# Expert value stream of the PEER stage: whole-row loads into three 8 KB slots, four high-part slots, two decode gather slots, and a later load of the second LN2 parameter row

A Trainium2 kernel in raw Bass, reviewed for correctness before it was run.

## The reference

~~~python
import math, functools
import jax, jax.numpy as jnp
from jax import lax
import numpy as np
D_MODEL = 2048
BATCH = 1
SEQ = 256
DEPTH = 1
DEC_BATCH = 8
DEC_SEQ = 8
PAST_LEN = 2048
PAGE_SIZE = 128
ATT_HEADS = 8
HEAD_DIM = 128
D_ATT = ATT_HEADS * HEAD_DIM
D_CONV = D_MODEL - D_ATT
CONV_WIDTH = 3
DIL_PAIRS = ((128, 1), (512, 4), (2048, 16))
ATT_WINDOW = max(w for w, _ in DIL_PAIRS)
BAND_BLOCK = 128
ROPE_THETA = 10000.0
PEER_HEADS = 8
N_SUBKEYS = 128
N_EXPERTS = N_SUBKEYS * N_SUBKEYS
PEER_KEY_DIM = 256
PEER_TOPK = 16
PEER_TOKEN_BLOCK = 128
PLE_DIM = 256
DEEPNORM_ALPHA = (2.0 * DEPTH) ** 0.25
DEEPNORM_BETA = (8.0 * DEPTH) ** -0.25
LN_EPS = 1e-5
kernel_name = "hymba_dilated_conv_peer_decoder_step"
def layer_norm(x, g, b):
    xf = x.astype(jnp.float32)
    mu = jnp.mean(xf, -1, keepdims=True)
    var = jnp.mean(jnp.square(xf - mu), -1, keepdims=True)
    return ((xf - mu) * lax.rsqrt(var + LN_EPS) * g + b).astype(x.dtype)
def rope(x, pos):
    half = HEAD_DIM // 2
    inv = ROPE_THETA ** (-jnp.arange(half, dtype=jnp.float32) / half)
    ang = pos.astype(jnp.float32)[:, None] * inv[None, :]
    cos = jnp.cos(ang)[None, :, None, :]
    sin = jnp.sin(ang)[None, :, None, :]
    xf = x.astype(jnp.float32)
    x1, x2 = xf[..., :half], xf[..., half:]
    return jnp.concatenate([x1 * cos - x2 * sin, x2 * cos + x1 * sin], -1).astype(x.dtype)
def split_projection(x, w_in):
    h = jnp.einsum('btd,de->bte', x, w_in)
    q, k, v, u, gb, gc = jnp.split(
        h, [D_ATT, 2 * D_ATT, 3 * D_ATT, 3 * D_ATT + D_CONV, 3 * D_ATT + 2 * D_CONV], axis=-1)
    B, T = x.shape[:2]
    heads = lambda a: a.reshape(B, T, ATT_HEADS, HEAD_DIM)
    return heads(q), heads(k), heads(v), gc * u, gb
def short_conv(z_ext, conv_w, T):
    return sum(conv_w[j] * z_ext[:, j:j + T] for j in range(CONV_WIDTH))
def dilated_branch_prompt(q, k, v, sub_w, d):
    B, T, H, Dh = q.shape
    L = T // d
    nb = -(-L // BAND_BLOCK)
    Lp = nb * BAND_BLOCK
    G = B * d
    def to_sub(a):
        return a.reshape(B, L, d, H, Dh).transpose(0, 2, 1, 3, 4).reshape(G, L, H, Dh)
    qs = jnp.pad(to_sub(q), ((0, 0), (0, Lp - L), (0, 0), (0, 0))).reshape(G, nb, BAND_BLOCK, H, Dh)
    def band_keys(a):
        a = jnp.pad(to_sub(a), ((0, 0), (BAND_BLOCK, Lp - L), (0, 0), (0, 0)))
        a = a.reshape(G, nb + 1, BAND_BLOCK, H, Dh)
        return jnp.concatenate([a[:, :-1], a[:, 1:]], axis=2)
    ks, vs = band_keys(k), band_keys(v)
    s = jnp.einsum('gnqhd,gnkhd->gnqhk', qs, ks,
                   preferred_element_type=jnp.float32) * (HEAD_DIM ** -0.5)
    qi = jnp.arange(BAND_BLOCK)[:, None]
    kj = jnp.arange(2 * BAND_BLOCK)[None, :]
    dist = BAND_BLOCK + qi - kj
    kpos = (jnp.arange(nb)[:, None] - 1) * BAND_BLOCK + jnp.arange(2 * BAND_BLOCK)[None, :]
    valid = ((dist >= 0) & (dist <= sub_w))[None] & (kpos >= 0)[:, None, :]
    s = jnp.where(valid[None, :, :, None, :], s, -jnp.inf)
    m = jnp.max(s, axis=-1)
    p = jnp.exp(s - m[..., None])
    l = jnp.sum(p, axis=-1)
    acc = jnp.einsum('gnqhk,gnkhd->gnqhd', p, vs.astype(jnp.float32))
    def from_sub(a):
        tail = a.shape[3:]
        a = a.reshape((B, d, Lp) + tail)[:, :, :L]
        return jnp.moveaxis(a, 1, 2).reshape((B, T) + tail)
    return from_sub(acc), from_sub(m), from_sub(l)
def dilated_branch_sample(q, k_all, v_all, sub_w, d):
    S = q.shape[1]
    n_buf = k_all.shape[1] - S
    idx = n_buf + jnp.arange(S)[:, None] - d * jnp.arange(sub_w + 1)[None, :]
    valid = idx >= 0
    idx = jnp.maximum(idx, 0)
    kg = k_all[:, idx]
    vg = v_all[:, idx]
    s = jnp.einsum('bshd,bsjhd->bshj', q, kg,
                   preferred_element_type=jnp.float32) * (HEAD_DIM ** -0.5)
    s = jnp.where(valid[None, :, None, :], s, -jnp.inf)
    m = jnp.max(s, axis=-1)
    p = jnp.exp(s - m[..., None])
    l = jnp.sum(p, axis=-1)
    acc = jnp.einsum('bshj,bsjhd->bshd', p, vg.astype(jnp.float32))
    return acc, m, l
def combine_branches(parts):
    big_m = functools.reduce(jnp.maximum, [m for _, m, _ in parts])
    num = sum(jnp.exp(m - big_m)[..., None] * acc for acc, m, _ in parts)
    den = sum(jnp.exp(m - big_m) * l for _, m, l in parts)
    return num / den[..., None]
def peer_ffn(x, w_q, sub_keys, u_tab, v_tab):
    B, T, D = x.shape
    N = B * T
    xf = x.reshape(N, D)
    q = jnp.einsum('nd,de->ne', xf, w_q).reshape(N, PEER_HEADS, 2, PEER_KEY_DIM // 2)
    sc = jnp.einsum('nhpc,pkc->nhpk', q, sub_keys, preferred_element_type=jnp.float32)
    s_top, i_top = lax.top_k(sc, PEER_TOPK)
    cand = s_top[:, :, 0, :, None] + s_top[:, :, 1, None, :]
    c_top, c_idx = lax.top_k(cand.reshape(N, PEER_HEADS, PEER_TOPK * PEER_TOPK), PEER_TOPK)
    e1 = jnp.take_along_axis(i_top[:, :, 0], c_idx // PEER_TOPK, axis=-1)
    e2 = jnp.take_along_axis(i_top[:, :, 1], c_idx % PEER_TOPK, axis=-1)
    experts = (e1 * N_SUBKEYS + e2).reshape(N, PEER_HEADS * PEER_TOPK)
    gates = jax.nn.softmax(c_top, axis=-1).reshape(N, PEER_HEADS * PEER_TOPK)
    n_blk = -(-N // PEER_TOKEN_BLOCK)
    pad = n_blk * PEER_TOKEN_BLOCK - N
    xb = jnp.pad(xf, ((0, pad), (0, 0))).reshape(n_blk, PEER_TOKEN_BLOCK, D)
    eb = jnp.pad(experts, ((0, pad), (0, 0))).reshape(n_blk, PEER_TOKEN_BLOCK, -1)
    gb = jnp.pad(gates, ((0, pad), (0, 0))).reshape(n_blk, PEER_TOKEN_BLOCK, -1)
    def block(args):
        xt, et, gt = args
        u = u_tab[et]
        h = jnp.einsum('nd,nkd->nk', xt, u, preferred_element_type=jnp.float32)
        a = (gt * jax.nn.gelu(h, approximate=False)).astype(v_tab.dtype)
        return jnp.einsum('nk,nkd->nd', a, v_tab[et])
    y = lax.map(block, (xb, eb, gb))
    return y.reshape(-1, D)[:N].reshape(B, T, D).astype(x.dtype)
def layer_tail(h, att, conv, p_i, w_out, ln1_g, ln1_b, peer_wq, peer_subkeys, peer_u, peer_v,
               ln2_g, ln2_b, ple_gate, ple_proj):
    B, T, _ = h.shape
    mixed = jnp.concatenate([att.reshape(B, T, D_ATT).astype(h.dtype), conv], axis=-1)
    mixed = jnp.einsum('bte,ed->btd', mixed, w_out)
    h = layer_norm(DEEPNORM_ALPHA * h + mixed, ln1_g, ln1_b)
    h = layer_norm(DEEPNORM_ALPHA * h + peer_ffn(h, peer_wq, peer_subkeys, peer_u, peer_v), ln2_g, ln2_b)
    gate = jax.nn.sigmoid(jnp.einsum('btd,de->bte', h, ple_gate))
    return h + gate * jnp.einsum('btp,pd->btd', p_i, ple_proj)
def setup_inputs(seed: int = 0) -> dict:
    key = jax.random.key(seed)
    ks = jax.random.split(key, 24)
    nrm = lambda k, shape, s: jax.random.normal(k, shape, jnp.float32) * s
    n_buf = min(ATT_WINDOW, PAST_LEN)
    d_in = 3 * D_ATT + 3 * D_CONV
    return {
        "x_prompt": nrm(ks[0], (BATCH, SEQ, D_MODEL), 1.0),
        "x_sample": nrm(ks[1], (DEC_BATCH, DEC_SEQ, D_MODEL), 1.0),
        "state_attn_k": nrm(ks[2], (DEPTH, DEC_BATCH, n_buf, ATT_HEADS, HEAD_DIM), 1.0),
        "state_attn_v": nrm(ks[3], (DEPTH, DEC_BATCH, n_buf, ATT_HEADS, HEAD_DIM), 1.0),
        "state_conv": nrm(ks[4], (DEPTH, DEC_BATCH, CONV_WIDTH - 1, D_CONV), 1.0),
        "p_prompt": nrm(ks[5], (DEPTH, BATCH, SEQ, PLE_DIM), 1.0),
        "p_sample": nrm(ks[6], (DEPTH, DEC_BATCH, DEC_SEQ, PLE_DIM), 1.0),
        "w_in": nrm(ks[7], (DEPTH, D_MODEL, d_in), D_MODEL ** -0.5),
        "w_conv": nrm(ks[8], (DEPTH, CONV_WIDTH, D_CONV), CONV_WIDTH ** -0.5),
        "w_out": nrm(ks[9], (DEPTH, D_MODEL, D_MODEL), D_MODEL ** -0.5 * DEEPNORM_BETA),
        "ln1_g": 1.0 + nrm(ks[10], (DEPTH, D_MODEL), 0.01),
        "ln1_b": nrm(ks[11], (DEPTH, D_MODEL), 0.01),
        "peer_wq": nrm(ks[12], (DEPTH, D_MODEL, PEER_HEADS * PEER_KEY_DIM), D_MODEL ** -0.5),
        "peer_subkeys": nrm(ks[13], (DEPTH, 2, N_SUBKEYS, PEER_KEY_DIM // 2), (PEER_KEY_DIM // 2) ** -0.5),
        "peer_u": nrm(ks[14], (DEPTH, N_EXPERTS, D_MODEL), D_MODEL ** -0.5),
        "peer_v": nrm(ks[15], (DEPTH, N_EXPERTS, D_MODEL), DEEPNORM_BETA),
        "ln2_g": 1.0 + nrm(ks[16], (DEPTH, D_MODEL), 0.01),
        "ln2_b": nrm(ks[17], (DEPTH, D_MODEL), 0.01),
        "ple_gate": nrm(ks[18], (DEPTH, D_MODEL, D_MODEL), D_MODEL ** -0.5),
        "ple_proj": nrm(ks[19], (DEPTH, PLE_DIM, D_MODEL), PLE_DIM ** -0.5),
    }
def reference(x_prompt, x_sample, state_attn_k, state_attn_v, state_conv, p_prompt, p_sample,
              w_in, w_conv, w_out, ln1_g, ln1_b, peer_wq, peer_subkeys, peer_u, peer_v,
              ln2_g, ln2_b, ple_gate, ple_proj):
    t_p = x_prompt.shape[1]
    t_s = x_sample.shape[1]
    pos_p = jnp.arange(t_p)
    pos_s = PAST_LEN + jnp.arange(t_s)
    h_p, h_s = x_prompt, x_sample
    kp, vp, cp, ksl, vsl, csl = [], [], [], [], [], []
    for i in range(DEPTH):
        tail = (w_out[i], ln1_g[i], ln1_b[i], peer_wq[i], peer_subkeys[i], peer_u[i], peer_v[i],
                ln2_g[i], ln2_b[i], ple_gate[i], ple_proj[i])
        q, k, v, z, gb = split_projection(h_p, w_in[i])
        q, k = rope(q, pos_p), rope(k, pos_p)
        att = combine_branches([dilated_branch_prompt(q, k, v, w // d, d) for w, d in DIL_PAIRS])
        z_ext = jnp.pad(z, ((0, 0), (CONV_WIDTH - 1, 0), (0, 0)))
        conv = gb * short_conv(z_ext, w_conv[i], t_p)
        keep_p = min(ATT_WINDOW, t_p)
        kp.append(k[:, t_p - keep_p:])
        vp.append(v[:, t_p - keep_p:])
        cp.append(z_ext[:, -(CONV_WIDTH - 1):])
        h_p = layer_tail(h_p, att, conv, p_prompt[i], *tail)
        q, k, v, z, gb = split_projection(h_s, w_in[i])
        q, k = rope(q, pos_s), rope(k, pos_s)
        k_all = jnp.concatenate([state_attn_k[i].astype(k.dtype), k], axis=1)
        v_all = jnp.concatenate([state_attn_v[i].astype(v.dtype), v], axis=1)
        att = combine_branches([dilated_branch_sample(q, k_all, v_all, w // d, d) for w, d in DIL_PAIRS])
        z_ext = jnp.concatenate([state_conv[i].astype(z.dtype), z], axis=1)
        conv = gb * short_conv(z_ext, w_conv[i], t_s)
        n_all = k_all.shape[1]
        keep_s = min(ATT_WINDOW, n_all)
        ksl.append(k_all[:, n_all - keep_s:])
        vsl.append(v_all[:, n_all - keep_s:])
        csl.append(z_ext[:, -(CONV_WIDTH - 1):])
        h_s = layer_tail(h_s, att, conv, p_sample[i], *tail)
    y_prompt, y_sample = h_p, h_s
    new_k_prompt, new_v_prompt, new_conv_prompt = jnp.stack(kp), jnp.stack(vp), jnp.stack(cp)
    new_k_sample, new_v_sample, new_conv_sample = jnp.stack(ksl), jnp.stack(vsl), jnp.stack(csl)
    return (y_prompt, y_sample, new_k_prompt, new_v_prompt, new_conv_prompt,
            new_k_sample, new_v_sample, new_conv_sample)
_drawn_inputs = setup_inputs
def setup_inputs(seed=0):
    import zlib
    import numpy as np
    out = dict(_drawn_inputs(seed))
    spreads = {}
    factors = {}
    for name, (base, spread) in spreads.items():
        noise = np.random.default_rng([zlib.crc32(name.encode()), seed]).standard_normal(out[name].shape)
        drawn = base * np.exp(spread * noise) if base else spread * noise
        out[name] = __import__('jax').numpy.asarray(drawn.astype(out[name].dtype))
    for name, factor in factors.items():
        out[name] = (out[name] * factor).astype(out[name].dtype)
    return out
~~~

## The kernel before

This version passed the check below.

Parts that the change does not touch are left out, as marked.

~~~python
import concourse.bass as bass
from concourse import mybir
from contextlib import ExitStack
D = 2048
HEADS, DH = 8, 128
DA = HEADS * DH
DC = D - DA
TP, NB, NS = 256, 8, 8
TS = NB * NS
N = TS + TP
PAST = 2048
KT = D // 128
SCALE = float(DH) ** -0.5
ALPHA = 2.0 ** 0.25
EPS = 1e-5
TILES = [(0, TS), (TS, 128), (TS + 128, 128)]
PH, NK, TOPK = 8, 128, 16
NF = 2 * PH
PLE = 256
CW = 512
KP = 4
PPC = KT // KP
GA, RA = 96, 8
OLD = 16 * GA
GB, RB = 128, 4
OLD_COLS, LAST_COLS = GA * RA, GB * RB
OLD_T, LAST_T = OLD_COLS // 128, LAST_COLS // 128
PARTS, OLD_P = 5, 3
KV_AT = (96, 112, 120, 48, 56, 64, 144)
KVS = len(KV_AT)
GAP = (1, 0, 1, 1, 0, 1, 1, 1)
SCOLS = GA * RA + TS + GB * RB
ZW = 2 + TP + NB * (2 + NS)
Z0 = 2 + TP
IN_CHUNKS = (0, 1, 2, 3, 4, 5, 6, 7, 10, 11, 8, 9)
NSLOT = 7
DSLOT = 3
PAIRS = PH * TOPK
HALF = D // 2
EG = 4
GROUPS = 2 * 128 // EG
PIECES = 2 * NK
RL, HS, ST = 5, 3, 3
T_ALL = [(t, g, (4 * t + g) % 8) for t in range(3) for g in range(4)]
T_MID = [(t, g, g + (4 if t else 0)) for t in range(3) for g in range(4)]
OUT_BANKS = ((0, 1, 4, 5), (2, 3, 6, 7))
T_LAST = [(t, g, OUT_BANKS[t // 2][g]) for t in range(3) for g in range(4)]
BUILD_BANKS = (2, 3, 6, 7)
SCORES = [(t, g, 4 * (g % 2) + t - 1) for g in range(4) for t in (1, 2)] + [(0, g, g) for g in range(2)]
T_ROUNDS = [(T_ALL, 8), (T_MID, 4), (T_LAST, 4)]
def decoder_step(nc, x_p, x_s, st_k, st_v, k_parts, v_parts, st_c, p_p, p_s, w_in, w_conv, w_out, ln1_g, ln1_b,
                 wq, subkeys, peer_u, peer_v, ln2_g, ln2_b, w_gate, w_ple,
                 c_ident, c_cos, c_sin, c_mp_add, c_mp_mul, c_ms_add, c_ms_mul, c_mc_add, c_mc_mul,
                 c_iota,
                 y_p, y_s, o_kp, o_vp, o_cp, o_ks, o_vs, o_cs):
    f32, f32r, bf16, u32, i32 = (mybir.dt.float32, mybir.dt.float32r, mybir.dt.bfloat16,
                                 mybir.dt.uint32, mybir.dt.int32)
    ALU = mybir.AluOpType
    ACT = mybir.ActivationFunctionType
    AX = mybir.AxisListType.X
    ds = bass.ds
    KB = 1024
    xp_v = x_p.rearrange("a (t p) d -> p (a t) d", p=128)
    xs_v = x_s.rearrange("b s d -> (b s) d")
# ... lines 65 to 71 left out
    ovp = o_vp.rearrange("a b (t p) h d -> p (a b t) (h d)", p=128)
    wiew = lambda w: w.rearrange("a (k p) e -> p (a k) e", p=128)
    wple_v = wiew(w_ple)
    u_tab = peer_u.rearrange("a n d -> (a n) d")
    v_tab = peer_v.rearrange("a n d -> (a n) d")
    yp_v = y_p.rearrange("a (t p) d -> p (a t) d", p=128)
    ys_v = y_s.rearrange("b s d -> (b s) d")
    BASE = 16512
# ... lines 80 to 86 left out
    zrows = at("conv_rows_out", [2 + 2 * NB, DC], f32, 72 * KB + 8 * ZW * 4)
    sc0 = at("decode_peer_scores", [128, NF // 2, NK], f32, 40 * KB)
    cand0 = at("decode_candidates", [128, PH, TOPK, TOPK], f32, 64 * KB)
    hot0 = at("decode_one_hot", [128, PH, TOPK, TOPK], f32, 72 * KB)
# ... lines 91 to 93 left out
    crow = at("conv_state_rows", [2 * NB, DC], f32, 72 * KB)
    kv = [at(f"cache_part{i}", [128, 2 * DA], f32, a * KB) for i, a in enumerate(KV_AT)]
    ln1 = at("ln1_gain_bias", [128, 2, D], f32, 48 * KB)
    qpt = at("peer_queries", [128, NF, N], f32, 64 * KB)
    gm = at("gate_matrix", [128, 2 * 128, NK], f32, 0)
    plew = at("ple_weights", [128, 2, D], f32, 0)
    ples = at("ple_out_early", [128, 3, D], f32, 16 * KB)
    pleo = at("ple_out", [128, 3, D], f32, 16 * KB)
    graw = at("gate_w_raw", [128, 2, KP, CW], f32, 40 * KB)
    ghi = at("gate_w_hi", [128, 2, KP, CW], f32r, 56 * KB)
    ln2 = at("ln2_gain_bias", [128, 2, D], f32, 160 * KB)
    thi2 = at("out_T_hi", [128, KT, N], f32r, 88 * KB)
    tlo2 = at("out_T_lo", [128, KT, N], f32r, 108 * KB)
    pnat = at("ple_tokens", [128, 3, PLE], f32, 44 * KB)
    pT = at("ple_T", [128, 2, N], f32, 60 * KB)
    glo = at("gate_w_lo", [128, 2, KP, CW], f32r, 128 * KB)
    gsig = at("gate_sigmoid", [128, 3, CW], f32, 144 * KB)
    qkv_s = at("qkv_decode", [TS, 3 * DA], f32, 96 * KB)
    qs = at("q_T_decode", [128, HEADS, TS], f32, 108 * KB)
    ks = at("k_T_decode", [128, HEADS, TS], f32, 110 * KB)
    qp = at("q_T_prompt", [128, HEADS, TP], f32, 112 * KB)
    kp = at("k_T_prompt", [128, HEADS, TP], f32, 120 * KB)
    xt = at("x_tokens", [128, 3, D], f32, 128 * KB)
    rtmp = at("rope_products", [128, 4, DA], f32, 128 * KB)
    psm = at("prompt_scores", [128, 2, 3, 128], f32, 144 * KB)
    ppt = at("prompt_probs_T", [128, 2, 3, 128], f32, 147 * KB)
    att = at("attention_T", [128, HEADS, N], f32, 128 * KB)
    ssm = at("decode_scores", [128, SCOLS], f32, 138 * KB)
    pta = at("probs_T_old", [128, OLD_T, 64], f32, 93 * KB + 256)
    ptb = at("probs_T_last", [128, LAST_T, 64], f32, 94 * KB + 768)
    ptc = at("probs_T_new", [TS, 64], f32, 143 * KB + 256)
    thi = at("act_T_hi", [128, KT, N], f32r, 152 * KB)
    tlo = at("act_T_lo", [128, KT, N], f32r, 172 * KB)
    ring = [at(f"expert_rows{i}", [128, D], f32, (152 if i < DSLOT else 96 - 24) * KB + i * 8 * KB) for i in range(NSLOT)]
    xd2 = at("decode_out_tokens", [128, D], f32, 152 * KB)
    xt2 = at("prompt_out_tokens", [128, 2, D], f32, 0)
    emov = at("one_hot_first_gated", [128, 2, EG, NK], f32, 176 * KB)
    esta = at("one_hot_second", [128, 2, EG, NK], f32, 180 * KB)
    V_AT = (136, 140, 148, 176, 144)
    vrl = [at(f"v_raw{i}", [128, HALF], f32, a * KB) for i, a in enumerate(V_AT)]
    vlo = [at(f"v_lo{i}", [128, HALF], f32r, a * KB) for i, a in enumerate(V_AT)]
    vhi = [at(f"v_hi{i}", [128, HALF], f32r, (180 + 4 * i) * KB) for i in range(HS)]
    S0 = 184 * KB
    top = at("top_values", [128, NF, TOPK], f32, S0)
    topi = at("top_keys", [128, NF, TOPK], u32, S0 + 1 * KB)
    topf = at("top_keys_f", [128, NF, TOPK], f32, S0 + 2 * KB)
    ctop = at("cand_top", [128, PH, TOPK], f32, S0 + 3 * KB)
    cidx = at("cand_index", [128, PH, TOPK], u32, S0 + 3 * KB + 512)
    cint = at("cand_rank_int", [128, 2, PH, TOPK], u32, S0 + 4 * KB)
    cflt = at("cand_rank", [128, 2, PH, TOPK], f32, S0 + 5 * KB)
    esel = at("expert_part", [128, 2, PH, TOPK], f32, S0 + 6 * KB)
    DECODE_SEL = (sc0[:, :, :], top, topi, topf, ctop, cidx, cint, cflt, esel, cand0, hot0)
    psc1 = at("first_peer_scores", [128, 2, 4, NK], f32, 56 * KB)
    psc2 = at("second_peer_scores", [128, 4, 4, NK], f32, 84 * KB)
    ctop_p = at("prompt_cand_top", [128, 2, PH, TOPK], f32, 92 * KB)
    esel_p = at("prompt_expert_part", [128, 2, 2, PH, TOPK], f32, 93 * KB)
    C0 = 48 * KB
    cand_c = at("chunk_candidates", [128, 2, TOPK, TOPK], f32, C0)
    hot_c = at("chunk_one_hot", [128, 2, TOPK, TOPK], f32, C0 + 2 * KB)
    top_c = at("chunk_top_values", [128, 4, TOPK], f32, C0 + 4 * KB)
    topi_c = at("chunk_top_keys", [128, 4, TOPK], u32, C0 + 4 * KB + 256)
    topf_c = at("chunk_top_keys_f", [128, 4, TOPK], f32, C0 + 4 * KB + 512)
    cidx_c = at("chunk_cand_index", [128, 2, TOPK], u32, C0 + 4 * KB + 768)
# ... lines 157 to 173 left out
    ident = small("identity", [128, 128], f32, 4)
    subT = small("subkeys_T", [128, 2, NK], f32, 4)
    iota = small("iota", [128, NK], f32, 4)
    mx = small("row_max", [128, 4], f32, 4)
    nmx = small("neg_row_max", [128, 2, 2], f32, 4)
# ... lines 179 to 198 left out
    off[0] = shared
    idx_p = small("experts", [128, 2, PAIRS], u32, 4)
    idx_d = small("experts_decode", [128, 64], u32, 4)
    gates = small("gates", [128, 3, 128], f32, 4)
    hdot = small("dots", [128, 3, 128], f32, 4)
    eT = small("expert_parts_T", [128, 2, 2, 128], f32, 4)
    aT = small("expert_weights_T", [128, 128], f32, 4)
    ghs = small("gate_matrix_hi", [128, ST, 2 * 128], f32r, 4)
    gls = small("gate_matrix_lo", [128, ST, 2 * 128], f32r, 4)
    assert BASE + off[0] <= 229344, off[0]
    subn = at("subkeys_rows", [128, 2, 128], f32, 76 * KB + 512)
    ctx = ExitStack()
    with ctx:
        PS = ctx.enter_context(nc.psum_tensor("psum", [128, 8, 512], f32))
        sem = lambda name: ctx.enter_context(nc.semaphore(name))
# ... lines 214 to 227 left out
        s_pT, s_pok, s_pv, s_po = sem("p_probs_T"), sem("p_probs_T_ok"), sem("p_out"), sem("p_out_copied")
        kv_in = [sem(f"cache_part_slot{i}_in") for i in range(KVS)]
        kv_used = sem("cache_part_used")
        q_pad = sem("q_pad_ready")
        d_score, d_neg, d_exp, d_prob = sem("d_scores"), sem("d_negmax"), sem("d_exp"), sem("d_probs")
        d_pT, d_pok = sem("d_probs_T"), sem("d_probs_T_ok")
        d_out, d_oT, d_oread = sem("d_out_copied"), sem("d_out_T"), sem("d_out_T_read")
        att_ok, att_hi, att_lo, conv_lo = sem("attention_done"), sem("attention_hi"), sem("attention_lo"), sem("conv_lo_ready")
        var_ok, std_ok = sem("ln_var_ready"), sem("ln_std_ready")
        ln_ok = sem("ln_done")
        ln1_in, ln2_in = sem("ln1_in"), sem("ln2_in")
        sc_psum, sc_ok = sem("scores_psum"), sem("scores_copied")
        ch_ok = sem("chunk_selected")
        g_sub, g_exp = sem("gate_logits"), sem("gate_exp")
        u_in = [sem(f"row_slot{i}_in") for i in range(NSLOT)]
        d_in = [sem(f"decode_row_slot{i}_in") for i in range(DSLOT)]
        idx_ok, u_free, d_free = sem("experts_known"), sem("prompt_row_done"), sem("decode_row_done")
        e_ok, eT_ps, eT_ok = sem("expert_parts_ready"), sem("expert_parts_T"), sem("expert_parts_T_copied")
        a_ok, aT_ps, aT_ok = sem("weights_ready"), sem("weights_T"), sem("weights_T_copied")
        em_ok, es_a, es_d = sem("one_hot_first_ready"), sem("one_hot_second_act"), sem("one_hot_second_dve")
        es_e, em_a = sem("one_hot_second_early"), sem("one_hot_first_act")
        ab_mm, ev_a, ev_d = sem("gate_matrix_psum"), sem("gate_matrix_act"), sem("gate_matrix_dve")
        act_step = sem("act_step")
        x_sc, x_acc = sem("x_scaled"), sem("x_in_sums")
        ple_out, ple_back = sem("ple_written"), sem("ple_read_back")
        v_raw = [sem(f"v_slot{i}_in") for i in range(RL)]
        ah_ok, al_ok, vh_ok = sem("gate_hi_ready"), sem("gate_lo_ready"), sem("v_hi_ready")
        vl_d, vd_used = sem("v_lo_dve"), sem("v_piece_used")
        y_rd = sem("prompt_sums_read")
        y_zero = sem("decode_sums_zeroed")
        dots, gelu_ok = sem("dots_ready"), sem("gelu_ready")
        pack_rd, pack_in = sem("pack_ready"), sem("packed_in")
        fold_in, xd_ok = sem("folded_in"), sem("decode_sums_folded")
        ple_in, pT_psum, pT_ok, ple_ps, ple_ok = (sem("ple_in"), sem("ple_T_psum"), sem("ple_T_ok"),
                                                  sem("ple_psum"), sem("ple_copied"))
        sig_ok, fin_ok = sem("sigmoid_ready"), sem("final_ready")
        out_s, kvcopy = sem("outputs_written"), sem("cache_copied")
        zrow_s = sem("conv_rows_written")
        W_MAIN, W_GATE = (raw, whi, wlo), (graw, ghi, glo)
        ydec = xt[:, 0, :]
        early = lambda g: GROUPS // 2 <= g < GROUPS * 3 // 4
        by_dve = lambda g: g >= GROUPS * 3 // 4 and g % 4 == 3
        def second_one_hot(g, j):
            return gm[:, EG * g + j, :] if early(g) else esta[:, g % 2, j, :]
        out_tile = lambda t: xd2[0:TS, :] if t == 0 else xt2[:, t - 1, :]
        def build_bank(g):
            return BUILD_BANKS[g % 4] if g < GROUPS // 2 else BUILD_BANKS[g % 2]
        def hots_act(g):
            return sum(not by_dve(x) and not early(x) for x in range(g + 1))
        def builds_act(g):
            return sum(not by_dve(x) for x in range(g + 1))
        def builds_dve(g):
            return sum(by_dve(x) for x in range(g + 1))
        first_act = lambda g: g < GROUPS // 2
        def firsts_act(g):
            return sum(first_act(x) for x in range(g + 1))
        def firsts_dve(g):
            return sum(not first_act(x) for x in range(g + 1))
        U_AT = {(7 * i) // 4: i for i in range(64)}
        W_AT = {118 + (15 * i) // 8: 64 + i for i in range(64)}
        DECODE_AT = {**U_AT, **W_AT}
        GELU_AT = 114
        FOLD_AT = 242
        ROOT_AT = 250
        block = ctx.enter_context(nc.Block())
        @block.sync
        def _(sp):
# ... lines 295 to 385 left out
            for k in range(piece[0] - 48, PPC):
                load_piece(w_out, k, 48 + k, k % 2)
            for c in range(1, 4):
                load_chunk(w_out, c, 48 + c * PPC, 0, (2, 1, 2, 1))
            sp.dma_start(ln1[:, 0, :], ln1_g.rearrange("a d -> (a d)").partition_broadcast(128)).then_inc(ln1_in, 16)
            sp.dma_start(ln1[:, 1, :], ln1_b.rearrange("a d -> (a d)").partition_broadcast(128)).then_inc(ln1_in, 16)
            for k in range(2):
                load_piece(wq, k, 64 + k, k)
            copies(12)
            for c in range(4):
                load_chunk(wq, c, 64 + c * PPC, 2 if c == 0 else 0, (2, 1, 2, 1))
            sp.wait_ge(ln_ok, 3)
            sp.dma_start(xt[TS:128, 0, :], xt[0:TS, 0, :]).then_inc(pack_in, 16)
            sp.wait_ge(w_lo_ready, 80)
            sp.dma_start(plew[:, :, :], wple_v).then_inc(ple_in, 16)
            sp.wait_ge(w_used, 80)
            sp.dma_start(pnat[:, 1:3, :], pp_v).then_inc(ple_in, 16)
            sp.dma_start(pnat[0:TS, 0, :], ps_v).then_inc(ple_in, 16)
            sp.wait_ge(ple_ok, 12)
            sp.dma_start(yp_v, ples[:, 1:3, :]).then_inc(ple_out, 16)
            sp.dma_start(ys_v, ples[0:TS, 0, :]).then_inc(ple_out, 16)
            v_rows = v_tab.rearrange("(k p) (h c) -> p k h c", p=128, h=2)
            for m in range(PIECES):
                if m == 0:
                    sp.wait_ge(x_acc, 1)
                if m == 2:
                    sp.wait_ge(x_acc, 2)
                if m == 3:
                    sp.wait_ge(ab_mm, GROUPS)
                if m == 4:
                    sp.wait_ge(x_acc, 3)
                if m >= RL:
                    sp.wait_ge(vd_used, m - RL + 1)
                sp.dma_start(vrl[m % RL][:, :], v_rows[:, m // 2, m % 2, :]).then_inc(v_raw[m % RL], 16)
                if m == FOLD_AT:
                    sp.wait_ge(d_free, 128)
                    sp.dma_start(xd2[0:TS, :], ydec[TS:128, :]).then_inc(fold_in, 16)
                    sp.dma_start(ln2[:, 0, :], ln2_g.rearrange("a d -> (a d)").partition_broadcast(128)).then_inc(ln2_in, 16)
                    sp.dma_start(ln2[:, 1, :], ln2_b.rearrange("a d -> (a d)").partition_broadcast(128)).then_inc(ln2_in, 16)
            sp.wait_ge(al_ok, NK)
            for k in range(2):
                load_piece(w_gate, k, 80 + k, k, W_GATE)
            sp.dma_start(pleo[:, 1:3, :], yp_v).then_inc(ple_back, 16)
            sp.dma_start(pleo[0:TS, 0, :], ys_v).then_inc(ple_back, 16)
            for c in range(4):
                load_chunk(w_gate, c, 80 + c * PPC, 2 if c == 0 else 0, (2, 2, 1, 1) if c == 0 else (1, 1, 0, 0), W_GATE)
            copies(16 * NB - copied[0])
            for c in range(4):
                sp.wait_ge(fin_ok, c + 1)
                cc = slice(c * CW, (c + 1) * CW)
                sp.dma_start(yp_v[:, :, cc], xt2[:, :, cc]).then_inc(out_s, 16)
                sp.dma_start(ys_v[:, cc], xd2[0:TS, cc]).then_inc(out_s, 16)
            sp.wait_ge(out_s, 16 * (2 + 2 * NB + 8))
            sp.wait_ge(kvcopy, 16 * 8 * 2 * NB)
        @block.gpsimd
        def _(pool):
            def low(pc, slot, bufs):
                pool.wait_ge(w_hi_ready, pc + 1)
                r_, h_, l_ = (b[:, slot, :, :] for b in bufs)
                nc.gpsimd.tensor_tensor(l_, r_, h_.bitcast(f32), ALU.subtract).then_inc(w_lo_ready, 1)
# ... lines 446 to 449 left out
            lows(0, 80)
            for n in range(2 * PAIRS):
                if n == 0 or n == PAIRS:
                    pool.wait_ge(idx_ok, n // PAIRS + 1)
                if n >= NSLOT:
                    pool.wait_ge(u_free, n - NSLOT + 1)
                pool.indirect_dma_start(ring[n % NSLOT][:, :], None, u_tab,
                                        bass.IndirectOffsetOnAxis(idx_p[:, n // PAIRS, n % PAIRS:n % PAIRS + 1], 0)).then_inc(u_in[n % NSLOT], 16)
            def decode_row(i):
                if i < DSLOT:
                    pool.wait_ge(u_free, max(n for n in range(2 * PAIRS) if n % NSLOT == i) + 1)
                else:
                    pool.wait_ge(d_free, i - DSLOT + 1)
                pool.indirect_dma_start(ring[i % DSLOT][:, :], None, u_tab if i < 64 else v_tab,
                                        bass.IndirectOffsetOnAxis(idx_d[:, i % 64:i % 64 + 1], 0)).then_inc(d_in[i % DSLOT], 16)
            pool.wait_ge(pack_rd, 1)
            for i in range(DSLOT):
                decode_row(i)
            for m in range(PIECES):
                if m in DECODE_AT and DECODE_AT[m] + DSLOT < 128:
                    decode_row(DECODE_AT[m] + DSLOT)
            pool.wait_ge(vd_used, PIECES)
            pool.wait_ge(xd_ok, 1)
            lows(80, 16, W_GATE)
        @block.scalar
        def _(act):
            A = nc.scalar.activation
# ... lines 477 to 584 left out
            def gate_exp(n, t):
                w = PAIRS // 2 if t == 0 else PAIRS
                act.wait_ge(g_sub, n + 1)
                A(gates[:, t, 0:w], gates[:, t, 0:w], ACT.Exp).then_inc(g_exp, 1)
# ... lines 589 to 598 left out
            def one_hots(g):
                n, c0 = g // (GROUPS // 2), EG * (g % (GROUPS // 2))
                if early(g):
                    act.wait_ge(pack_rd, 1)
                elif g >= 2:
                    act.wait_ge(ab_mm, g - 1)
                else:
                    act.wait_ge(u_free, PAIRS)
                for j in range(EG):
                    m = A(second_one_hot(g, j), iota[:, :], ACT.Abs, bias=eT[:, n, 1, c0 + j:c0 + j + 1], scale=-1.0)
# ... lines 609 to 626 left out
            def build_copy(g):
                act.wait_ge(ab_mm, g + 1)
                A(gm[:, EG * g:EG * g + EG, :].rearrange("p a c -> p (a c)"), PS[:, build_bank(g), :], ACT.Copy).then_inc(ev_a, 1)
            def ple_T_copy(t):
# ... lines 631 to 654 left out
            one_hots(0)
            for g in range(GROUPS // 2):
                if g + 1 < GROUPS // 2:
                    one_hots(g + 1)
                build_copy(g)
                if g == 12:
                    gate_exp(2, 0)
                if g >= GROUPS // 4 * 3 // 2:
                    for x in range(2):
                        one_hots(GROUPS // 2 + 2 * (g - GROUPS // 4 * 3 // 2) + x)
            dots_gelu(1, 2, 128)
            weights_copy(1)
            scale_tokens(2)
            for g in range(GROUPS // 2, GROUPS):
                if g + 2 < GROUPS and not by_dve(g + 2) and not early(g + 2):
                    one_hots(g + 2)
                if not by_dve(g):
                    build_copy(g)
            act.wait_ge(ev_a, builds_act(GROUPS - 1))
            act.wait_ge(ev_d, builds_dve(GROUPS - 1))
            act.wait_ge(pack_rd, 1)
            for m in range(PIECES):
                k = m // 2
                if m == GELU_AT:
                    dots_gelu(2, 0, 64)
                if m % 2 == 0:
                    if k >= ST:
                        act.wait_ge(vd_used, 2 * (k - ST) + 2)
                    A(ghs[:, k % ST, :], gm[:, :, k], ACT.Copy).then_inc(ah_ok, 1)
                if m >= HS:
                    act.wait_ge(vd_used, m - HS + 1)
                act.wait_ge(v_raw[m % RL], 16 * (m // RL + 1))
                if m == 0:
                    act.wait_ge(u_free, 2 * PAIRS)
                A(vhi[m % HS][:, :], vrl[m % RL][:, :], ACT.Copy).then_inc(vh_ok, 1)
                if m == ROOT_AT:
                    layer_norm_root(3)
            layer_norm_root(4)
            hi(80, 0, W_GATE)
            hi(81, 1, W_GATE)
            transposed_hi(2, 0, 8)
            layer_norm_root(5)
            transposed_hi(2, 8, 12)
            def sigmoids(c, bank):
                act.wait_ge(w_used, c * PPC + 84)
                if not (isinstance(c, int) and c == 0):
                    act.wait_ge(fin_ok, c)
                for t in range(3):
                    r = TILES[t][1]
                    m = A(gsig[0:r, t, :], PS[0:r, bank + t, :], ACT.Sigmoid)
                m.then_inc(sig_ok, 1)
            for p in range(2, 4 * PPC):
                hi(80 + p, p % 2, W_GATE)
# ... lines 708 to 711 left out
        def _(dve):
            V = nc.vector
# ... lines 714 to 738 left out
            def rope(t):
# ... lines 740 to 745 left out
                tm = [rtmp[0:r, j, :].rearrange("p (h d) -> p h d", h=hd) for j in range(4)]
                for j, (a, b) in enumerate(((x1, cb), (x2, sb_), (x2, cb), (x1, sb_))):
                    m = V.tensor_tensor(tm[j], a, b, ALU.mult)
                link(m)
# ... lines 750 to 814 left out
            for h in range(HEADS):
# ... lines 816 to 822 left out
                dve.wait_ge(s_exp, h + 1)
                for q, (a, b) in enumerate(((0, 128), (128, 384))):
                    m = V.scalar_tensor_tensor(out=w[:, a:b], in0=w[:, a:b], scalar=1.0, in1=mp_mul[:, a:b],
                                               op0=ALU.mult, op1=ALU.mult, accum_out=rs[:, q:q + 1])
# ... lines 827 to 977 left out
            def top_candidates(sel, r, h1):
# ... lines 979 to 984 left out
                link(V.tensor_tensor(cand[0:r, h0:h1, :, :], tv[:, :, 0, :].unsqueeze(3).broadcast_to(full),
                                     tv[:, :, 1, :].unsqueeze(2).broadcast_to(full), ALU.add))
                cf = lambda h: cand[0:r, h, :, :].rearrange("p a c -> p (a c)")
                for h in range(h0, h1):
                    m = V.max(ctop[0:r, h, 0:8], cf(h))
# ... lines 990 to 996 left out
            def top_ranks(sel, r, h1):
                h0 = 0
                _, _, _, _, ctop, cidx, cint, cflt, _, cand, _ = sel
                cf = lambda h: cand[0:r, h, :, :].rearrange("p a c -> p (a c)")
                for h in range(h0, h1):
                    m = V.max(ctop[0:r, h, 8:16], cf(h))
# ... lines 1003 to 1019 left out
            def top_experts(n, t):
# ... lines 1021 to 1026 left out
                o = idx_d[:, :] if t == 0 else idx_p[:, t - 1, :]
                link(V.scalar_tensor_tensor(out=o, in0=e1, scalar=float(NK), in1=e2, op0=ALU.mult, op1=ALU.add))
                if t > 0:
                    V.memset(mx[:, 0:1], 0.0).then_inc(idx_ok, 1)
# ... lines 1031 to 1062 left out
            def prompt_dot(t, j):
                n = (t - 1) * PAIRS + j
                g = ring[n % NSLOT][:, :]
                dve.wait_ge(u_in[n % NSLOT], 16 * (n // NSLOT + 1))
                V.scalar_tensor_tensor(out=g, in0=g, scalar=1.0, in1=xt[:, t, :], op0=ALU.mult, op1=ALU.mult,
                                       accum_out=hdot[:, t, j:j + 1]).then_inc(u_free, 1)
            def weigh(n, t, w):
                dve.wait_ge(gelu_ok, n + 1)
                link(V.tensor_tensor(hdot[:, t, 0:w], hdot[:, t, 0:w], gates[:, t, 0:w], ALU.mult))
                V.memset(mx[:, 2:3], 0.0).then_inc(a_ok, 1)
            def one_hots(g):
                n, e, c0 = g // (GROUPS // 2), g % 2, EG * (g % (GROUPS // 2))
                dve.wait_ge(aT_ok, n + 1)
                if g >= 2:
                    dve.wait_ge(ab_mm, g - 1)
                for j in range(EG):
                    c = c0 + j
# ... lines 1080 to 1085 left out
            def build_copy(g):
                dve.wait_ge(ab_mm, g + 1)
                V.tensor_scalar(gm[:, EG * g:EG * g + EG, :].rearrange("p a c -> p (a c)"), PS[:, build_bank(g), :], 1.0, None,
                                ALU.mult).then_inc(ev_d, 1)
            decode_sel = (DECODE_SEL, 128, PH // 2)
            after_dot = {1: {8: lambda: select(2, 1), 24: lambda: select(2, 2), 40: lambda: select(2, 3),
                             56: lambda: top_experts(1, 2)},
                         2: {8: lambda: top_keys(*decode_sel), 16: lambda: top_keys_rest(*decode_sel),
                             24: lambda: top_candidates(*decode_sel), 32: lambda: top_ranks(*decode_sel),
                             40: lambda: top_select(*decode_sel, 0), 48: lambda: top_select(*decode_sel, 1)}}
            for t in (1, 2):
                for j in range(PAIRS):
                    prompt_dot(t, j)
                    if j in after_dot[t]:
# ... lines 1100 to 1105 left out
                    if t == 2 and j == 4:
                        weigh(0, 1, 128)
                dve.wait_ge(u_free, t * PAIRS)
                V.memset(mx[:, 3:4], 0.0).then_inc(dots, 1)
            weigh(1, 2, 128)
            for g in range(GROUPS // 2, GROUPS + 2):
                if g < GROUPS:
                    one_hots(g)
                if g - 2 >= GROUPS // 2 and by_dve(g - 2):
                    build_copy(g - 2)
            def decode_op(i):
                g = ring[i % DSLOT][:, :]
                dve.wait_ge(d_in[i % DSLOT], 16 * (i // DSLOT + 1))
                if i < 64:
                    if i == 0:
# ... lines 1121 to 1144 left out
            def centre(n, t, parts):
                r = TILES[t][1]
                dve.wait_ge(std_ok, n + 1)
                link(V.reciprocal(std[0:r, 1:2], std[0:r, 0:1]))
                w = D // len(parts)
                for c, x in enumerate(parts):
                    cc = slice(c * w, (c + 1) * w)
                    m = V.scalar_tensor_tensor(out=out_tile(t)[:, cc], in0=x, scalar=mv2[0:r, t, 0:1], in1=ln2[0:r, 0, cc],
                                               op0=ALU.subtract, op1=ALU.mult)
                link(m)
                if t == 1:
                    V.memset(mx[:, 0:1], 0.0).then_inc(y_rd, 1)
            def finish(t):
                r = TILES[t][1]
                x = out_tile(t)
                V.scalar_tensor_tensor(out=x, in0=x, scalar=std[0:r, 1:2], in1=ln2[0:r, 1, :],
                                       op0=ALU.mult, op1=ALU.add).then_inc(ln_ok, 1)
            def decode_sums():
                dve.wait_ge(d_free, 128)
                dve.wait_ge(fold_in, 16)
                link(V.tensor_tensor(xd2[0:TS, :], xd2[0:TS, :], ydec[0:TS, :], ALU.add))
                V.memset(mx[:, 2:3], 0.0).then_inc(xd_ok, 1)
            def decode_centre():
                dve.wait_ge(ln2_in, 32)
                centre(3, 0, (xd2[0:TS, :],))
            decode_parts = [xd2[0:TS, c * CW:(c + 1) * CW] for c in range(4)]
            decode_norm = {243: decode_sums, 245: lambda: moments(0, decode_parts), 247: lambda: variance(0),
                           251: decode_centre, 253: lambda: finish(0)}
            for m in range(PIECES):
                k = m // 2
                if m % 2 == 0:
                    dve.wait_ge(ah_ok, k + 1)
                    V.tensor_tensor(gls[:, k % ST, :], gm[:, :, k], ghs[:, k % ST, :].bitcast(f32), ALU.subtract).then_inc(al_ok, 1)
                dve.wait_ge(vh_ok, m + 1)
                V.tensor_tensor(vlo[m % RL][:, :], vrl[m % RL][:, :],
                                vhi[m % HS][:, :].bitcast(f32), ALU.subtract).then_inc(vl_d, 1)
                if m in DECODE_AT:
                    decode_op(DECODE_AT[m])
                if m in decode_norm:
                    decode_norm[m]()
            dve.wait_ge(vd_used, PIECES)
            sums = [[PS[:, b, :] for b in OUT_BANKS[t]] for t in range(2)]
            moments(1, sums[0])
            variance(1)
            centre(4, 1, sums[0])
            finish(1)
            transposed_lo(2, 0, 4)
            moments(2, sums[1])
            variance(2)
            transposed_lo(2, 4, 8)
            centre(5, 2, sums[1])
            finish(2)
            transposed_lo(2, 8, 12)
            dve.wait_ge(ple_back, 32)
            for c in range(4):
                dve.wait_ge(sig_ok, c + 1)
                cc = slice(c * CW, (c + 1) * CW)
                for t in range(3):
                    r = TILES[t][1]
                    m = V.tensor_tensor(gsig[0:r, t, :], gsig[0:r, t, :], pleo[0:r, t, cc], ALU.mult)
                link(m)
                for t in range(3):
# ... lines 1207 to 1210 left out
        def _(pe):
            MM, TR = nc.tensor.matmul, nc.tensor.transpose
# ... lines 1213 to 1299 left out
            for h in range(HEADS):
# ... lines 1301 to 1309 left out
                if h >= 2:
                    pe.wait_ge(s_po, h - 1)
                vals = lambda t: qkv_p[:, t, 2 * DA + h * DH:2 * DA + (h + 1) * DH]
                MM(PS[:, 4 + e, 0:128], vals(0), ppt[:, e, 0, :], start=True, stop=True)
                MM(PS[:, 4 + e, 128:256], vals(0), ppt[:, e, 1, :], start=True, stop=False)
# ... lines 1315 to 1323 left out
            def batch_scores(b):
                pe.wait_ge(q_pad, b + 1)
                for i, (bank, c0) in enumerate(((0, 0), (0, 256), (1, 0), (2, 0), (2, 256))):
                    n = b * 2 * PARTS + i
                    keys = kv[n % KVS][:, :].rearrange("p (h c) -> p h c", h=HEADS)
# ... lines 1329 to 1455 left out
            def build(g):
# ... lines 1457 to 1462 left out
                elif early(g):
                    pe.wait_ge(es_e, g - GROUPS // 2 + 1)
                else:
                    pe.wait_ge(es_a, hots_act(g))
# ... lines 1467 to 1469 left out
                for j in range(EG):
                    m = MM(PS[:, build_bank(g), j * NK:(j + 1) * NK], second_one_hot(g, j), emov[:, g % 2, j, :], start=True, stop=True)
                m.then_inc(ab_mm, 1)
            part_transposes(0)
            pe.wait_ge(ple_in, 48)
# ... lines 1475 to 1495 left out
            pe.wait_ge(x_sc, 1)
            add_tokens(1, range(4)).then_inc(x_acc, 1)
            pe.wait_ge(aT_ok, 1)
            for g in range(GROUPS // 2):
                build(g)
            pe.wait_ge(ev_a, GROUPS // 2)
            weight_transposes(1)
            pe.wait_ge(aT_ok, 2)
            for g in range(GROUPS // 2, GROUPS):
                build(g)
                if g == GROUPS // 2 + 3:
                    pe.wait_ge(x_sc, 2)
                    add_tokens(2, (2, 3)).then_inc(x_acc, 1)
            for i in range(2):
                evacuated(GROUPS - 2 + i)
                a = add_tokens(2, (i,))
            a.then_inc(x_acc, 1)
            pe.wait_ge(ev_a, builds_act(GROUPS - 1))
            pe.wait_ge(ev_d, builds_dve(GROUPS - 1))
            for m in range(PIECES):
                k, h = m // 2, m % 2
# ... lines 1517 to 1519 left out
                for t in range(2):
                    tc = slice(t * 128, (t + 1) * 128)
                    for c in range(2):
                        cc = slice(c * CW, (c + 1) * CW)
                        i = split_mm(PS[:, 4 * h + 2 * t + c, :], (ghs[:, k % ST, tc], gls[:, k % ST, tc]),
                                     (vhi[m % HS][:, cc], vlo[m % RL][:, cc]), False, k == NK - 1)
                i.then_inc(vd_used, 1)
            pe.wait_ge(ln_ok, 4)
            pe.wait_ge(y_rd, 1)
# ... lines 1529 to 1579 left out
_INS = ["x_prompt", "x_sample", "state_attn_k", "state_attn_v", "state_conv", "p_prompt", "p_sample",
        "w_in", "w_conv", "w_out", "ln1_g", "ln1_b", "peer_wq", "peer_subkeys", "peer_u", "peer_v",
        "ln2_g", "ln2_b", "ple_gate", "ple_proj"]
_OUTS = [(1, TP, D), (NB, NS, D), (1, 1, TP, HEADS, DH), (1, 1, TP, HEADS, DH), (1, 1, 2, DC),
         (1, NB, PAST, HEADS, DH), (1, NB, PAST, HEADS, DH), (1, NB, 2, DC)]
def kernel(**inputs):
# ... lines 1586 to 1591 left out
    def give(name, a):
        a = _np.ascontiguousarray(a)
        arrays[name] = a
        args.append(nc.dram_tensor(name, a.shape, _mybir.dt.from_np(a.dtype), kind="ExternalInput").ap())
# ... lines 1596 to 1613 left out
    consts = [_np.eye(128, dtype=_np.float32), cos, sin, *_masks(),
              _np.tile(_np.arange(NK, dtype=_np.float32), (128, 1))]
    for i, a in enumerate(consts):
        give(f"const_{i}", a)
    for i, shape in enumerate(_OUTS):
        args.append(nc.dram_tensor(f"out_{i}", shape, _mybir.dt.float32, kind="ExternalOutput").ap())
# ... lines 1620 to 1623 left out
~~~

## The change

The change loads each 128-row block of `peer_v` with one 1 MiB DMA into a whole-row slot, where two half-row DMAs were used before. Three row slots replace five half slots, and the high-part ring grows from three to four, so ScalarE can run further ahead of the matmuls. The space comes from the decode gather ring, which drops from three slots to two. It also comes from the LN2 bias, which is loaded once the third row slot has retired, so the decode tile's final affine step moves behind the piece loop.

~~~diff
--- before.py
+++ after.py
@@ -33,15 +33,16 @@
 ZW = 2 + TP + NB * (2 + NS)
 Z0 = 2 + TP
 IN_CHUNKS = (0, 1, 2, 3, 4, 5, 6, 7, 10, 11, 8, 9)
 NSLOT = 7
-DSLOT = 3
+DSLOT, USLOT = 2, 3
 PAIRS = PH * TOPK
 HALF = D // 2
 EG = 4
 GROUPS = 2 * 128 // EG
 PIECES = 2 * NK
-RL, HS, ST = 5, 3, 3
+RL, HS, ST = 6, 4, 3
+VP = RL // 2
 T_ALL = [(t, g, (4 * t + g) % 8) for t in range(3) for g in range(4)]
 T_MID = [(t, g, g + (4 if t else 0)) for t in range(3) for g in range(4)]
 OUT_BANKS = ((0, 1, 4, 5), (2, 3, 6, 7))
 T_LAST = [(t, g, OUT_BANKS[t // 2][g]) for t in range(3) for g in range(4)]
@@ -123,17 +124,18 @@
     ptb = at("probs_T_last", [128, LAST_T, 64], f32, 94 * KB + 768)
     ptc = at("probs_T_new", [TS, 64], f32, 143 * KB + 256)
     thi = at("act_T_hi", [128, KT, N], f32r, 152 * KB)
     tlo = at("act_T_lo", [128, KT, N], f32r, 172 * KB)
-    ring = [at(f"expert_rows{i}", [128, D], f32, (152 if i < DSLOT else 96 - 24) * KB + i * 8 * KB) for i in range(NSLOT)]
+    ring = [at(f"expert_rows{i}", [128, D], f32, (152 if i < USLOT else 96 - 24) * KB + i * 8 * KB) for i in range(NSLOT)]
     xd2 = at("decode_out_tokens", [128, D], f32, 152 * KB)
     xt2 = at("prompt_out_tokens", [128, 2, D], f32, 0)
     emov = at("one_hot_first_gated", [128, 2, EG, NK], f32, 176 * KB)
     esta = at("one_hot_second", [128, 2, EG, NK], f32, 180 * KB)
-    V_AT = (136, 140, 148, 176, 144)
-    vrl = [at(f"v_raw{i}", [128, HALF], f32, a * KB) for i, a in enumerate(V_AT)]
-    vlo = [at(f"v_lo{i}", [128, HALF], f32r, a * KB) for i, a in enumerate(V_AT)]
-    vhi = [at(f"v_hi{i}", [128, HALF], f32r, (180 + 4 * i) * KB) for i in range(HS)]
+    V_AT = (136, 144, 168)
+    vrow = [at(f"v_rows{i}", [128, D], f32, a * KB) for i, a in enumerate(V_AT)]
+    vrl = [at(f"v_raw{i}", [128, HALF], f32, (V_AT[i // 2] + 4 * (i % 2)) * KB) for i in range(RL)]
+    vlo = [at(f"v_lo{i}", [128, HALF], f32r, (V_AT[i // 2] + 4 * (i % 2)) * KB) for i in range(RL)]
+    vhi = [at(f"v_hi{i}", [128, HALF], f32r, (176 + 4 * i) * KB) for i in range(HS)]
     S0 = 184 * KB
     top = at("top_values", [128, NF, TOPK], f32, S0)
     topi = at("top_keys", [128, NF, TOPK], u32, S0 + 1 * KB)
     topf = at("top_keys_f", [128, NF, TOPK], f32, S0 + 2 * KB)
@@ -249,9 +251,9 @@
         ab_mm, ev_a, ev_d = sem("gate_matrix_psum"), sem("gate_matrix_act"), sem("gate_matrix_dve")
         act_step = sem("act_step")
         x_sc, x_acc = sem("x_scaled"), sem("x_in_sums")
         ple_out, ple_back = sem("ple_written"), sem("ple_read_back")
-        v_raw = [sem(f"v_slot{i}_in") for i in range(RL)]
+        v_raw = [sem(f"v_rows{i}_in") for i in range(VP)]
         ah_ok, al_ok, vh_ok = sem("gate_hi_ready"), sem("gate_lo_ready"), sem("v_hi_ready")
         vl_d, vd_used = sem("v_lo_dve"), sem("v_piece_used")
         y_rd = sem("prompt_sums_read")
         y_zero = sem("decode_sums_zeroed")
@@ -403,26 +405,25 @@
             sp.dma_start(pnat[0:TS, 0, :], ps_v).then_inc(ple_in, 16)
             sp.wait_ge(ple_ok, 12)
             sp.dma_start(yp_v, ples[:, 1:3, :]).then_inc(ple_out, 16)
             sp.dma_start(ys_v, ples[0:TS, 0, :]).then_inc(ple_out, 16)
-            v_rows = v_tab.rearrange("(k p) (h c) -> p k h c", p=128, h=2)
-            for m in range(PIECES):
-                if m == 0:
+            v_rows = v_tab.rearrange("(k p) d -> p k d", p=128)
+            for k in (0, 2, 1, *range(3, NK)):
+                if k == 0:
                     sp.wait_ge(x_acc, 1)
-                if m == 2:
-                    sp.wait_ge(x_acc, 2)
-                if m == 3:
-                    sp.wait_ge(ab_mm, GROUPS)
-                if m == 4:
+                if k == 2:
+                    sp.wait_ge(u_free, 2 * PAIRS)
+                if k == 1:
                     sp.wait_ge(x_acc, 3)
-                if m >= RL:
-                    sp.wait_ge(vd_used, m - RL + 1)
-                sp.dma_start(vrl[m % RL][:, :], v_rows[:, m // 2, m % 2, :]).then_inc(v_raw[m % RL], 16)
-                if m == FOLD_AT:
+                if k >= VP:
+                    sp.wait_ge(vd_used, 2 * (k - VP) + 2)
+                sp.dma_start(vrow[k % VP][:, :], v_rows[:, k, :]).then_inc(v_raw[k % VP], 16)
+                if k == FOLD_AT // 2:
                     sp.wait_ge(d_free, 128)
                     sp.dma_start(xd2[0:TS, :], ydec[TS:128, :]).then_inc(fold_in, 16)
                     sp.dma_start(ln2[:, 0, :], ln2_g.rearrange("a d -> (a d)").partition_broadcast(128)).then_inc(ln2_in, 16)
-                    sp.dma_start(ln2[:, 1, :], ln2_b.rearrange("a d -> (a d)").partition_broadcast(128)).then_inc(ln2_in, 16)
+            sp.wait_ge(vd_used, PIECES - 4)
+            sp.dma_start(ln2[:, 1, :], ln2_b.rearrange("a d -> (a d)").partition_broadcast(128)).then_inc(ln2_in, 16)
             sp.wait_ge(al_ok, NK)
             for k in range(2):
                 load_piece(w_gate, k, 80 + k, k, W_GATE)
             sp.dma_start(pleo[:, 1:3, :], yp_v).then_inc(ple_back, 16)
@@ -682,9 +683,9 @@
                         act.wait_ge(vd_used, 2 * (k - ST) + 2)
                     A(ghs[:, k % ST, :], gm[:, :, k], ACT.Copy).then_inc(ah_ok, 1)
                 if m >= HS:
                     act.wait_ge(vd_used, m - HS + 1)
-                act.wait_ge(v_raw[m % RL], 16 * (m // RL + 1))
+                act.wait_ge(v_raw[k % VP], 16 * (k // VP + 1))
                 if m == 0:
                     act.wait_ge(u_free, 2 * PAIRS)
                 A(vhi[m % HS][:, :], vrl[m % RL][:, :], ACT.Copy).then_inc(vh_ok, 1)
                 if m == ROOT_AT:
@@ -1164,13 +1165,13 @@
                 dve.wait_ge(fold_in, 16)
                 link(V.tensor_tensor(xd2[0:TS, :], xd2[0:TS, :], ydec[0:TS, :], ALU.add))
                 V.memset(mx[:, 2:3], 0.0).then_inc(xd_ok, 1)
             def decode_centre():
-                dve.wait_ge(ln2_in, 32)
+                dve.wait_ge(ln2_in, 16)
                 centre(3, 0, (xd2[0:TS, :],))
             decode_parts = [xd2[0:TS, c * CW:(c + 1) * CW] for c in range(4)]
             decode_norm = {243: decode_sums, 245: lambda: moments(0, decode_parts), 247: lambda: variance(0),
-                           251: decode_centre, 253: lambda: finish(0)}
+                           251: decode_centre}
             for m in range(PIECES):
                 k = m // 2
                 if m % 2 == 0:
                     dve.wait_ge(ah_ok, k + 1)
@@ -1181,8 +1182,10 @@
                 if m in DECODE_AT:
                     decode_op(DECODE_AT[m])
                 if m in decode_norm:
                     decode_norm[m]()
+            dve.wait_ge(ln2_in, 32)
+            finish(0)
             dve.wait_ge(vd_used, PIECES)
             sums = [[PS[:, b, :] for b in OUT_BANKS[t]] for t in range(2)]
             moments(1, sums[0])
             variance(1)
~~~

## The check

The check is the build for the chip, then a run in the instruction-level simulator with its race detector on. The run must end, and the outputs must be finite and agree with the reference within bounds. The ways it can end:

A. it passes
B. a data race: two accesses to the same memory (SBUF, PSUM or DRAM) that nothing orders, a PSUM bank conflict among them
C. a semaphore race: a wait that different increments can meet, or an increment or clear that is not ordered with a wait and can change what the wait sees
D. deadlock or hang: instructions wait on each other for ever, whether the build finds the cycle, the simulator stops, or the run times out
E. NaN or inf turns up in an output or on the way
F. wrong values: finite, but they differ from the reference by more than the check allows
G. a read of memory that was never written or still holds another tile's data, or an access out of bounds
H. the build refuses the kernel: no space, an operand or instruction that the hardware rules do not allow, or a check of the builder such as low-precision accumulation
I. the chip stops the program with an error

## The review, before the run

**Layout, in KB.**
- `vrow` takes 136–144, 144–152 and 168–176. `vhi` takes 176–192.
- `xt` tiles 1 and 2 are 136–144 and 144–152. `ring[2]` is 168–176. `emov` and `esta` are 176–184.
- `ln2` is 160–176, so its second row lies exactly on `vrow[2]`.

**First fills of the row slots: safe.**
- k=0 waits `x_acc` 1, so `add_tokens(1, ...)` has read tile 1.
- k=1 waits `x_acc` 3, after the last part of tile 2.
- k=2 waits `u_free` 256. The last prompt row in `ring[2]` is n=254, and decode now uses only rings 0 and 1.

**Row slot reuse: safe.**
- Row k waits `vd_used` 2(k−3)+2, so both halves of row k−3 have been multiplied.
- `(m % 6)//2` equals `(m//2) % 3`, so the half views match the row slot.
- The order 0, 2, 1, 3… keeps each `v_raw` semaphore's loads in order, and 16·(k//3+1) matches the count. Each slot has its own semaphore, and a refill is ordered behind the previous wait.

**`vhi` over the one-hots: safe.** `vhi[0]` now covers `emov`. ScalarE waits for all of `ev_a` and `ev_d` before the piece loop. Group 63 is evacuated by VectorE after `ab_mm` 64, so every one-hot read is over. Reuse at m waits `vd_used` m−3, which is right for HS=4. The range 184–192 keeps the m=0 wait on `u_free`.

**Decode ring: safe.** Rows 0 and 1 wait `u_free` 253 and 254, and later rows wait `d_free` i−1. `d_in[i % 2]` expects 16·(i//2+1). The fold into `xd2` waits `d_free` 128.

**Overwrite of `vrow[2]` by the LN2 bias: safe as data.** The last row with k%3=2 is 125, pieces 250 and 251. `sp.wait_ge(vd_used, PIECES - 4)` is 252, which covers both.

**Progress: no cycle found.** The fold needs `d_free` 128, reached at m=236. The second LN2 load needs PE through m=251. VectorE publishes `vl_d` for 251 before it enters `decode_centre`. `finish(0)` is now behind the loop, and PE needs `ln_ok` 4 only after its own loop. `std` still holds tile 0's value there, since `variance(1)` comes later.

**Least trusted: `ln2_in`.** Both rows still increment this one semaphore by 16. Previously the only wait was for the total, 32. Now `decode_centre` has `dve.wait_ge(ln2_in, 16)` and is meant to know that row 0 landed.

The second load is issued after `vd_used` 252. That needs VectorE only up to `vlo` of m=251, because `.then_inc(vl_d, 1)` precedes `decode_norm[251]`. PE can finish m=251 and SP can issue the bias load before VectorE has passed the wait for 16.

SP itself does not wait on `ln2_in` before the second load. `fold_in` belongs to another transfer, and nothing behind `vd_used` 252 waits on `ln2_in`. The fear is that both loads are in flight, when a mixture of their increments could bring the count to 16.

The Trainium skill's DMA page says transfers on one queue do not complete in FIFO order, and that two in-flight DMAs on one semaphore can satisfy a wait early.

In simulated time the gain load has roughly a dozen pieces of slack, so values should come out right and the count should already be 16. If both can be in flight, an ordering check should object to the second increment against the wait. Other shown multi-load waits ask for the full total, and ring loads have per-slot semaphores. A detector that treats same-queue DMAs as FIFO would let it through.

**Numerics:** unchanged. Each expert row keeps the same (k, p) index, and the split into high and low parts is the same.

Chances: A 0.27, B 0.06, C 0.58, D 0.03, E 0.01, F 0.02, G 0.01, H 0.02, I 0.00.

Forecast: C

## The result

The version read memory that it had not written, or went out of bounds.

~~~text
RuntimeError: Attempt to read data for sbuf tensor v_raw0_112 (id: 69) accessed memory that's potentially conflicting with
  - v_rows0_109 (line 84, 
~~~

## The repair

A later version passed the same check. Against the failing version:

~~~diff
--- before.py
+++ after.py
@@ -126,19 +126,19 @@
     thi = at("act_T_hi", [128, KT, N], f32r, 152 * KB)
     tlo = at("act_T_lo", [128, KT, N], f32r, 172 * KB)
     ring = [at(f"expert_rows{i}", [128, D], f32, (152 if i < USLOT else 96 - 24) * KB + i * 8 * KB) for i in range(NSLOT)]
     xd2 = at("decode_out_tokens", [128, D], f32, 152 * KB)
     xt2 = at("prompt_out_tokens", [128, 2, D], f32, 0)
     emov = at("one_hot_first_gated", [128, 2, EG, NK], f32, 176 * KB)
     esta = at("one_hot_second", [128, 2, EG, NK], f32, 180 * KB)
     V_AT = (136, 144, 168)
     vrow = [at(f"v_rows{i}", [128, D], f32, a * KB) for i, a in enumerate(V_AT)]
-    vrl = [at(f"v_raw{i}", [128, HALF], f32, (V_AT[i // 2] + 4 * (i % 2)) * KB) for i in range(RL)]
+    vrl = [vrow[i // 2][:, (i % 2) * HALF:(i % 2 + 1) * HALF] for i in range(RL)]
     vlo = [at(f"v_lo{i}", [128, HALF], f32r, (V_AT[i // 2] + 4 * (i % 2)) * KB) for i in range(RL)]
     vhi = [at(f"v_hi{i}", [128, HALF], f32r, (176 + 4 * i) * KB) for i in range(HS)]
     S0 = 184 * KB
     top = at("top_values", [128, NF, TOPK], f32, S0)
     topi = at("top_keys", [128, NF, TOPK], u32, S0 + 1 * KB)
     topf = at("top_keys_f", [128, NF, TOPK], f32, S0 + 2 * KB)
     ctop = at("cand_top", [128, PH, TOPK], f32, S0 + 3 * KB)
     cidx = at("cand_index", [128, PH, TOPK], u32, S0 + 3 * KB + 512)
     cint = at("cand_rank_int", [128, 2, PH, TOPK], u32, S0 + 4 * KB)
~~~

## Why

**The fault.** The change gives one piece of memory two declarations, and it writes through one and reads through the other. These lines declare it:

`vrow = [at(f"v_rows{i}", [128, D], f32, a * KB) for i, a in enumerate(V_AT)]`

`vrl = [at(f"v_raw{i}", [128, HALF], f32, (V_AT[i // 2] + 4 * (i % 2)) * KB) for i in range(RL)]`

Each `at(...)` makes a tensor of its own. `D` is 2048 fp32 values, or 8 KB per partition, so `v_rows0` covers 136–144 KB. `HALF` is 1024 values, or 4 KB, so `v_raw0` covers 136–140 KB and `v_raw1` covers 140–144 KB. The addresses agree, but the tensors are different objects.

The old load wrote `vrl[m % RL]`, and ScalarE read the same `vrl[m % RL]`. The new load is `sp.dma_start(vrow[k % VP][:, :], v_rows[:, k, :])`, while the reader is unchanged: `A(vhi[m % HS][:, :], vrl[m % RL][:, :], ACT.Copy)`. No changed line writes `vrl` any more.

**Order of events.**
1. Sync waits `x_acc` 1 and loads row k=0 into `vrow[0]`. Those bytes now belong to `v_rows0`.
2. ScalarE reaches m=0, where k=0. It waits for `v_raw[0]` to reach 16 and for `u_free` to reach 256.
3. ScalarE reads `vrl[0]`, which is `v_raw0`. The simulator finds the bytes held by `v_rows0` and refuses the read.

The message, as far as it is shown, names this pair: a read for `v_raw0_112`, conflicting with `v_rows0_109`. The m=0 copy on ScalarE is the first read of `v_raw0`. VectorE's read of the same piece comes after it, behind `dve.wait_ge(vh_ok, m + 1)`. The fault is therefore one of ownership, not of order or of missing data: the load had landed when the read was refused.

**The repair.** One line removes it:

`vrl = [vrow[i // 2][:, (i % 2) * HALF:(i % 2 + 1) * HALF] for i in range(RL)]`

The halves are now slices of the row tensor, so the DMA, the ScalarE copy and the VectorE subtraction all use the tensor that was written. The slice offset is 0 or 1024 elements, which is the same 0 or 4 KB as before. No address, wait or instruction order changes. The bytes moved were already right, so the repair makes the declaration agree with the use and thereby satisfies the checker. It does not alter the data flow.

`vlo` stays a separate tensor over the same bytes, and the repaired version passes. That overlay fits the same rule: VectorE writes `vlo` before the matmuls read `vlo`, and the next row load rewrites those bytes before anything reads them through `vrow` again.

**What had nothing to do with it.** The repair leaves alone the ring sizes, `USLOT`, the row order 0, 2, 1, the fourth `vhi` slot, the moved `finish(0)` and the two `ln2_in` waits. The repaired version passes with all of them.

**What stays open.** The message is cut off, so it may have listed further tensors. The passing run shows that the check does not object to `dve.wait_ge(ln2_in, 16)`. It does not show whether that is because of the detector's rules for one queue or because of timing.

## On a chip

This fault should do no harm on a chip. By the code, `v_raw0` and the first half of `v_rows0` are the same bytes, and the read waits for the full 16 of that row's load; the Trainium skill's SBUF page describes an engine operand as a start address with steps and counts, with no tensor identity. No chip run is shown.

## The review in hindsight

The review missed the fault and gave G a chance of 0.01. The step that went wrong is "so the half views match the row slot" under "Row slot reuse: safe". It proved that the slot indices agree, and it assumed that the halves were views.

They were not. `vrl` is built by `at(f"v_raw{i}", ...)`, a fresh tensor, whereas real views elsewhere in the kernel are slices or bitcasts, such as `ydec = xt[:, 0, :]`. Listing writers and readers by tensor name would have shown it: the diff replaces the load's destination `vrl[m % RL]` with `vrow[k % VP]`, and the copy into `vhi` still reads `vrl[m % RL]`, which nothing in the change writes.

The forecast rested on `ln2_in`, where two loads share one semaphore and `decode_centre` waits for 16. The repaired version keeps those lines and passes, so this check does not fail on them. The review had noted that a detector treating one queue as FIFO would let the wait through. The skill's warning is about two in-flight loads on one semaphore; no chip run is shown.

## What to carry to other kernels

When a change merges or splits a buffer, list the writer and the reader of every byte by declared tensor, not only by address. Separate tensors over the same bytes passed here where each read followed a write through the same tensor, as with `vlo`. Where one instruction writes a whole and another reads a part, make the part a slice of the whole, because the simulator can refuse the read through a second declaration even when address and order are right.
